# Transformer block with latent attention, mLSTM, a mixed-head layer and FFN

A Trainium2 kernel in raw Bass, and a series of changes to it. Each change is traced through the code, then its result is given.

Weights stream from HBM by the sync queue into a ring of NRAW = 4 raw units; ACT and DVE split each weight half of kind "w" into a high and a low part, and `proj` multiplies every tile as three matmuls that accumulate in one PSUM bank. Activations sit in SBUF as blocks of 256 token columns, and most scratch is carved by column number out of one buffer, AR, which successive phases use again. Python generators such as `proj` yield every few tiles, and `pipe` weaves those steps between the per-head stages of each attention-like part. `Queue` gives each engine one semaphore: `mark` adds one increment and returns a token, and `wait` makes an engine wait for that count. Dictionaries of tokens such as `free`, `tk_t` and `rdy` carry the read and write dependencies between engines.

## The inputs

The reference program's inputs, by name, type and shape:

~~~text
x: float32 [1, 256, 2048]
positions: int32 [1, 256]
mla_w_in: float32 [1, 2048, 3136]
mla_q_norm: float32 [1, 512]
mla_w_qb: float32 [1, 512, 3072]
mla_kv_norm: float32 [1, 512]
mla_w_kvb: float32 [1, 512, 4096]
mla_w_out: float32 [1, 2048, 2048]
ml_w_in: float32 [1, 2048, 8208]
ml_conv_w: float32 [1, 4, 2048]
ml_conv_b: float32 [1, 2048]
ml_gate_b: float32 [1, 16]
ml_head_norm: float32 [1, 2048]
ml_w_out: float32 [1, 2048, 2048]
ln_w: float32 [2, 2048]
ln_b: float32 [2, 2048]
w_in_2: float32 [1, 2048, 5400]
w_out_2: float32 [1, 2048, 2048]
norm_mix_2: float32 [1, 2048]
norm_ffn_2: float32 [1, 2048]
q_gain_2: float32 [1, 64]
k_gain_2: float32 [1, 64]
cmp_pos_2: float32 [1, 2, 32, 64]
cmp_w1_2: float32 [1, 2, 2048, 64]
cmp_w2_2: float32 [1, 2, 64, 64]
rel_table_2: float32 [32, 8]
conv_w_2: float32 [1, 3, 512]
sgu_w_2: float32 [1, 8, 128, 128]
sgu_b_2: float32 [1, 8, 128]
group_gain_2: float32 [1, 2048]
w_ffn_gate_2: float32 [1, 2048, 5632]
w_ffn_up_2: float32 [1, 2048, 5632]
w_ffn_down_2: float32 [1, 5632, 2048]
~~~

## The kernel

This version passes the check below. Parts that the changes do not touch are left out, as marked.

~~~python
from contextlib import ExitStack
import numpy as np
import concourse.bass as bass
from concourse import mybir
F32 = mybir.dt.float32
I32 = mybir.dt.int32
FR = mybir.dt.float32r
ALU = mybir.AluOpType
ACT = mybir.ActivationFunctionType
AX = mybir.AxisListType.X
T = 256
DM = 2048
NEG = -1.0e30
EPS = 1e-6
ALPHA = 4.0 ** 0.25
HCOLS = 1024
NRAW = 4
NW = 4
LAG = 1
FFN_HALF = 22
KO = 4
def tile_order(n_blocks, nk, ko):
    order = [(b, k) for k in range(nk) for b in range(ko)]
    return order + [(b, k) for b in range(ko, n_blocks) for k in range(nk)]
def weight_tiles():
    tiles = []
    def t_blocks(src, blocks, rows, ko=0, row0=0):
        for b, k in tile_order(len(blocks), rows // 128, ko):
            tiles.append((src, row0 + k * 128, blocks[b], "w"))
    def r(a, n):
        return list(range(a, a + n))
    t_blocks("mla_w_in", [r(128 * b, 128) for b in range(8)] + [r(1024, 64) * 2], DM, KO)
    t_blocks("mla_w_in", [r(1088 + 128 * b, 128) for b in range(16)], DM)
# ... lines 34 to 75 left out
def tile_width(t):
    return 128 if t[3] == "bd" else len(t[2])
# ... lines 78 to 89 left out
def mix_rows():
    rows = []
    for i in range(4):
        rows += list(range(64 * i, 64 * i + 64)) + list(range(64 * (4 + i), 64 * (4 + i) + 64))
    return np.array(list(range(512, 2048)) + rows)
PCOL = {}
# ... lines 96 to 101 left out
NP = _n
CCOL = {}
# ... lines 104 to 109 left out
NC_ = _n
def rel_bucket(n):
    n = np.maximum(n, 0)
    nf = np.maximum(n, 1).astype(np.float32)
    large = 16 + (np.log(nf / np.float32(16)) / np.float32(np.log(64.0)) * np.float32(16)).astype(np.int32)
    return np.where(n < 16, n, np.minimum(large, 31))
def constants():
    c = np.zeros((128, NC_), np.float32)
    def put(name, a):
        a = np.asarray(a, np.float32)
        o, w = CCOL[name]
        c[:a.shape[0], o:o + a.shape[1]] = a
# ... lines 122 to 143 left out
    put("invf", np.tile(f, 4)[:, None])
# ... lines 145 to 147 left out
    put("eps", np.tile([[1e-6, 1e-5, np.pi / 2, 0.0]], (128, 1)))
    return c, late
class Queue:
    def __init__(self, eng, sem):
        self.eng, self.sem, self.n, self.seen = eng, sem, 0, {}
    def wait(self, *toks):
        for t in toks:
            if t is None:
                continue
            if isinstance(t, list):
                self.wait(*t)
                continue
            s, v = t
            if self.seen.get(id(s), 0) < v:
                self.eng.wait_ge(s, v)
                self.seen[id(s)] = v
    def mark(self, ins):
        ins.then_inc(self.sem, 1)
        self.n += 1
        return (self.sem, self.n)
    def last(self):
        return (self.sem, self.n) if self.n else None
class Ahead(dict):
    def __init__(self, work, n):
        super().__init__()
        self.work, self.n, self.made = work, n, 0
    def __getitem__(self, k):
        while self.made <= k + self.n and next(self.work, "end") != "end":
            self.made += 1
        return super().__getitem__(k)
def build(nc, dr, out, dumps):
    with ExitStack() as ctx:
        def sem(name):
            return ctx.enter_context(nc.semaphore(name))
        top = [nc.sbuf_base + 31 & ~31]
        def sb(name, cols, dt=F32, at=None):
            if at is None:
                at = top[0]
                top[0] += -(-4 * cols // 32) * 32
            return nc.alloc_sbuf_tensor_at(name, [128, cols], dt, offset=at)
# ... lines 188 to 192 left out
        X = sb("X", 4096)
        xh0 = top[0]
        XH = sb("XH", 4096, FR)
        xl0 = top[0]
        XL = sb("XL", 4096, FR)
        raw = sb("raw", NRAW * 2 * HCOLS)
        WH = sb("WH", NW * HCOLS, FR)
        WL = sb("WL", NW * HCOLS, FR)
# ... lines 201 to 203 left out
        AR = sb("AR", 21504, at=a0_)
        def ar(o, n):
            return AR[:, o:o + n]
        def ar_r(name, o, n):
            return sb(name, n, FR, at=a0_ + 4 * o)
        bank = [ctx.enter_context(nc.psum_tensor(f"bank{i}", [128, 512], F32)) for i in range(8)]
        PE = Queue(nc.tensor, sem("s_pe"))
        DV = Queue(nc.vector, sem("s_dve"))
        AC = Queue(nc.scalar, sem("s_act"))
        SP = Queue(nc.sync, sem("s_sp"))
# ... lines 214 to 222 left out
        def V_(name, *a, w=(), **k):
            DV.wait(*w)
            return DV.mark(vec[name](*a, **k))
        def V(name, *a, w=(), **k):
            DV.wait(DV.last())
            return V_(name, *a, w=w, **k)
        def A_(out_, in_, func, w=(), **k):
            AC.wait(*w)
            return AC.mark(nc.scalar.activation(out_, in_, func, **k))
        def A(out_, in_, func, w=(), **k):
            AC.wait(AC.last())
            return A_(out_, in_, func, w=w, **k)
        def mm(o, lhsT, rhs, start, stop):
            return nc.tensor.matmul(o, lhsT, rhs, start=start, stop=stop)
        def P(name, rows=128):
            o, w = PCOL[name]
            return pv[0:rows, o:o + w]
        def C(name, rows=128):
            o, w = CCOL[name]
            return cst[0:rows, o:o + w]
        def blk(t, i, n=1):
            return t[:, i * T:(i + n) * T]
        def prev(d, i):
            return d[i] if i >= 0 else None
        def pipe(n, stages, filler=None, pieces=0, at=(0,)):
            slots, k, done = (n + len(stages) - 1) * len(at), 0, 0
            for step in range(n + len(stages) - 1):
                for s in range(len(stages) - 1, -1, -1):
                    if s in at:
                        k += 1
                        go(filler, pieces * k // slots - done)
                        done = pieces * k // slots
                    if 0 <= step - s < n:
                        stages[s](step - s)
        def then(*gens):
            for g in gens:
                yield from g
        def go(gen, n=None):
            while gen is not None and (n is None or n > 0):
                if next(gen, "end") == "end":
                    return
                n = None if n is None else n - 1
        tiles = weight_tiles()
        places, kinds = pack_tiles(tiles)
        n_units = len(kinds) // 2
        last_tile = {}
        for i, (hf, c) in enumerate(places):
            last_tile[hf] = i
        split_no, n_ = {}, 0
        for hf, kd in enumerate(kinds):
            if kd == "w":
                split_no[hf] = n_
                n_ += 1
        st = {"tile": 0, "split": 0, "loaded": -1}
        left = {u: [kd != "none" for kd in kinds[2 * u:2 * u + 2]].count(True) for u in range(n_units)}
        freed = {u: [] for u in range(n_units)}
        read_by_pe, split_done = {}, {}
        def raw_half(hf):
            o = (hf // 2 % NRAW) * 2 * HCOLS + (hf % 2) * HCOLS
            return raw[:, o:o + HCOLS]
        def landed(hf):
            u = hf // 2
            return (s_raw[u % NRAW], 16 * (u // NRAW + 1))
        def load(u):
            if u >= NRAW:
                SP.wait(freed[u - NRAW])
            o = (u % NRAW) * 2 * HCOLS
            nc.sync.dma_start(raw[:, o:o + 2 * HCOLS], dr["W"][u]).then_inc(s_raw[u % NRAW], 16)
            st["loaded"] = u
        def raw_read(hf, tok):
            u = hf // 2
            left[u] -= 1
            freed[u].append(tok)
            if left[u] == 0 and u + NRAW < n_units:
                load(u + NRAW)
        def pump():
            while st["split"] < len(kinds):
                hf = st["split"]
                if kinds[hf] != "w":
                    st["split"] += 1
                    continue
                i = split_no[hf]
                if hf // 2 > st["loaded"] or (i >= NW and i - NW + LAG not in read_by_pe):
                    return
                o = (i % NW) * HCOLS
                wh, wl = WH[:, o:o + HCOLS], WL[:, o:o + HCOLS]
                free_ = read_by_pe[i - NW] if i >= NW else None
                t = A_(wh, raw_half(hf), ACT.Copy, w=[landed(hf), free_])
                split_done[hf] = V_("tt", wl, raw_half(hf), wh.bitcast(F32), ALU.subtract, w=[t, landed(hf), free_])
                st["split"] += 1
                raw_read(hf, split_done[hf])
        def take():
            i = st["tile"]
            st["tile"] += 1
            hf, c = places[i]
            w = tile_width(tiles[i])
            if kinds[hf] == "w":
                PE.wait(split_done[hf])
                o = (split_no[hf] % NW) * HCOLS + c
                return WH[:, o:o + w], WL[:, o:o + w]
            PE.wait(landed(hf))
            return raw_half(hf)[:, c:c + w]
        def used(ins):
            i = st["tile"] - 1
            hf = places[i][0]
            if last_tile[hf] != i:
                return None
            t = PE.mark(ins)
            if kinds[hf] == "w":
                read_by_pe[split_no[hf]] = t
            else:
                raw_read(hf, t)
            pump()
            return t
        free = {i: None for i in range(8)}
        BIG = [0, 1, 2]
        turn = [0]
        def next_bank():
            b = BIG[turn[0] % len(BIG)]
            turn[0] += 1
            PE.wait(free[b])
            return b
        def mul(o, wt, xh, xl, first, last):
            wh, wl = wt
            o = o[0:wh.shape[1], :]
            mm(o, wh, xh, first, False)
            mm(o, wh, xl, False, False)
            return mm(o, wl, xh, False, last)
        def proj(n_blocks, xh, xl, nk, evac, ko=0, rdy=None, pre=None):
            last = {}
            kb = [0, 1, 2, 3]
            at = {}
            for n, k in tile_order(n_blocks, nk, ko):
                if k == 0:
                    if n < ko:
                        at[n] = kb[n]
                        PE.wait(free[kb[n]])
                    else:
                        at[n] = next_bank()
                if rdy is not None:
                    PE.wait(rdy[k])
                wt = take()
                ins = mul(bank[at[n]][:, 0:T], wt, blk(xh, k), blk(xl, k), k == 0, k == nk - 1)
                t = used(ins)
                if k == nk - 1:
                    last[n] = t or PE.mark(ins)
                    if n == ko - 1 and pre is not None:
                        pre()
                    if n >= ko:
                        free[at[n]] = evac(n, bank[at[n]][:, 0:T], last[n])
                    elif n == ko - 1:
                        for m in range(ko):
                            free[at[m]] = evac(m, bank[at[m]][:, 0:T], last[m])
                if k % 4 == 3:
                    yield
        def proj_tm(n_blocks, xh, xl, nk, width, evac, every=4):
            for n in range(n_blocks):
                bs = [next_bank(), next_bank()]
                for k in range(nk):
                    wh, wl = take()
                    for tb in range(2):
                        o = bank[bs[tb]][:, 0:width]
                        s = slice(k * T + tb * 128, k * T + (tb + 1) * 128)
                        mm(o, xh[:, s], wh, k == 0, False)
                        mm(o, xh[:, s], wl, False, False)
                        ins = mm(o, xl[:, s], wh, False, k == nk - 1)
                    t = used(ins)
                    if k % every == every - 1 and k < nk - 1:
                        yield
                tk = t or PE.mark(ins)
                for tb in range(2):
                    free[bs[tb]] = evac(n, tb, bank[bs[tb]], tk)
                yield
        ones = C("ones")
        ident = C("ident")
        def total(src, w, n=1, b=4):
            PE.wait(free[b], *w)
            for k in range(n):
                ins = mm(bank[b][:, 0:T], ones, src[:, k * T:(k + 1) * T], k == 0, k == n - 1)
            return PE.mark(ins)
        def rstd(dst, src, n, eps_col, w=()):
            o = CCOL["eps"][0] + eps_col
            rows = dst.shape[0]
            A(dst, src, ACT.Ln, scale=1.0 / n, bias=cst[0:rows, o:o + 1], w=w)
            return A(dst, dst, ACT.Exp, scale=-0.5)
        def halves(src, hi, lo, w=(), scale=None):
            if scale is None:
                t = A_(hi, src, ACT.Copy, w=w)
                return V_("tt", lo, src, hi.bitcast(F32), ALU.subtract, w=[t])
            t = A_(hi, src, ACT.Copy, scale=scale, w=w)
            return V_("stt", lo, src, scale, hi.bitcast(F32), ALU.mult, ALU.subtract, w=[t])
        def scaled_halves(src, gains, rs, hi, lo, t):
            th, out_ = {}, []
            for i in range(5):
                if i < 4:
                    t2 = V_("stt", blk(src, i), blk(src, i), gains[:, i:i + 1], rs, ALU.mult, ALU.mult, w=[t])
                    th[i] = A_(blk(hi, i), blk(src, i), ACT.Copy, w=[t2])
                if i > 0:
                    out_.append(V_("tt", blk(lo, i - 1), blk(src, i - 1), blk(hi, i - 1).bitcast(F32),
                                   ALU.subtract, w=[th[i - 1]]))
            return out_
        dump_n = [0]
        def dump(name, ap):
            if name in dumps:
                nc.scalar.wait_ge(DV.sem, DV.n)
                nc.scalar.wait_ge(AC.sem, AC.n)
                nc.scalar.dma_start(dumps[name], ap).then_inc(s_out, 16)
                dump_n[0] += 1
                nc.scalar.wait_ge(s_out, 16 * dump_n[0])
                t = AC.mark(nc.scalar.activation(small[:, 63:64], cst[:, 0:1], ACT.Copy))
                DV.wait(t)
                PE.wait(t)
        for q in range(4):
            nc.sync.dma_start(X[:, q * 1024:(q + 1) * 1024], dr["x"][:, q * 1024:(q + 1) * 1024]).then_inc(s_x[q], 16)
            if q == 0:
                load(0)
        posi = sb("posi", T, I32, at=a0_ + 4 * 19456)
        for u in range(1, NRAW):
            load(u)
        nc.scalar.dma_start(posi[:, :], dr["pos"][0:1, :].broadcast_to([128, T])).then_inc(s_pos, 16)
        nc.scalar.dma_start(pv[:, :], dr["pv"][:, :]).then_inc(s_pv, 16)
        nc.scalar.dma_start(cst[:, :], dr["cst"][:, :]).then_inc(s_cst, 16)
        t_cst, t_pv = (s_cst, 16), (s_pv, 16)
        rdy = {}
        for q in range(4):
            s = slice(q * 1024, (q + 1) * 1024)
            t = halves(X[:, s], XH[:, s], XL[:, s], w=[(s_x[q], 16)])
            if q == 0:
                pump()
            for k in range(4 * q, 4 * q + 4):
                rdy[k] = t
        Vt, Z = ar(0, 4096), ar(4096, 4096)
        CH, CL, KH, KL = (ar_r(n, 8192 + 1024 * i, 1024) for i, n in enumerate(("CH", "CL", "KH", "KL")))
        qr = [ar(12288, 1024), ar(13312, 1024)]
        krm = ar(14336, 2048)
        cos, sin = ar(16384, 256), ar(16640, 256)
        Pm = [ar(16896 + 384 * i, 384) for i in range(2)]
        PT = [ar(17664 + 384 * i, 384) for i in range(2)]
        gt = [ar(18432 + 256 * i, 256) for i in range(2)]
        rt = [ar(18944 + 256 * i, 256) for i in range(2)]
        posf, ang, tmp = ar(19712, 256), ar(19968, 256), ar(20224, 256)
        rsx, rsy = ar(20480, 256), ar(20736, 256)
        ko_ = ar(20992, 512)
        qn = sb("QN", 4096, at=xh0)
        kn = sb("KN", 4096, at=xl0)
        cq, ckv, sqc, krT, kr12 = ar(0, 1024), ar(1024, 1024), ar(2048, 1024), AR[0:64, 3072:3328], ar(3328, 512)
        def ev_c(n, ps, tk):
            if n == 8:
                return V_("copy", krT, ps[0:64, :], w=[tk])
            return V_("copy", (cq if n < 4 else ckv)[:, n % 4 * T:(n % 4 + 1) * T], ps, w=[tk])
        cp_ = proj(9, XH, XL, 16, ev_c, ko=KO, rdy=rdy)
        go(cp_, 20)
        DV.wait(t_cst, t_pv)
# ... lines 476 to 500 left out
        def ev_zm(n, ps, tk):
            if raw_z[0] == n:
                raw_z[0] += 1
                return A_(blk(Z, n), ps, ACT.Copy, w=[tk])
            return A_(blk(Z, n), ps, ACT.Silu, w=[tk])
# ... lines 506 to 571 left out
        def st_scores(h):
            while h // 4 not in t_grp:
                go(gen, 1)
            S = bank[3 + h % 2]
# ... lines 576 to 585 left out
        def st_max(h):
            S, m = bank[3 + h % 2], mx[h % 2]
            V_("red", m[:, 0:1], S[:, 0:128], AX, ALU.max, w=[tk_s[h], prev(tk_e, h - 2)])
            V_("red", m[:, 1:2], S[:, 128:384], AX, ALU.max)
            tk_n[h] = V("ts", m, m, -sc, None, ALU.mult)
        def st_exp(h):
            S, m = bank[3 + h % 2], mx[h % 2]
            A_(Pm[h % 2][:, 0:128], S[:, 0:128], ACT.Exp, scale=sc, bias=m[:, 0:1], accum_out=ss[h % 2][:, 0:1],
               w=[tk_n[h], prev(tk_t, h - 2), prev(tk_r, h - 2)])
            tk_e[h] = A_(Pm[h % 2][:, 128:384], S[:, 128:384], ACT.Exp, scale=sc, bias=m[:, 1:2],
                         accum_out=ss[h % 2][:, 1:2])
            free[3 + h % 2] = tk_e[h]
        def st_norm(h):
            s, p = ss[h % 2], Pm[h % 2]
            V_("recip", s, s, w=[tk_e[h]])
            V("ts", p[:, 0:128], p[:, 0:128], s[:, 0:1], None, ALU.mult)
            tk_r[h] = V_("ts", p[:, 128:384], p[:, 128:384], s[:, 1:2], None, ALU.mult)
        def st_turn(h):
            b, p = bank[5 + h % 2], Pm[h % 2]
            PE.wait(free[5 + h % 2], tk_r[h])
            for j in range(3):
                ins = nc.tensor.transpose(b[:, 128 * j:128 * j + 128], p[:, 128 * j:128 * j + 128], ident)
            tk_t[h] = PE.mark(ins)
        def st_copy(h):
            tk_c[h] = free[5 + h % 2] = A_(PT[h % 2], bank[5 + h % 2][:, 0:384], ACT.Copy,
                                           w=[tk_t[h], prev(tk_o, h - 2)])
        def st_pv(h):
            PE.wait(tk_c[h], free[7])
            mm(bank[7][:, 0:T], Vt[:, h * 128:(h + 1) * 128], PT[h % 2][:, 0:256], True, False)
            tk_o[h] = PE.mark(mm(bank[7][:, 128:T], Vt[:, 2048 + h * 128:2048 + (h + 1) * 128],
                                 PT[h % 2][:, 256:384], False, True))
        def st_gate(h):
            tk_g[h] = free[7] = V_("tt", gt[h % 2], bank[7][:, 0:T], blk(Z, h), ALU.mult,
                                   w=[tk_o[h], prev(tk_h, h - 2), t_z])
            rdy[h] = halves(gt[h % 2], blk(XH, h), blk(XL, h), w=[tk_g[h], tk_o[h]])
            tk_h[h] = rdy[h]
# ... lines 622 to 627 left out
        def ev_res(D):
            def ev(n, ps, tk):
                t = V_("stt", blk(D, n), blk(X, n), ALPHA, ps, ALU.mult, ALU.add, w=[tk])
                if n == 0:
                    V("copy", acc[:, :], blk(D, 0))
                else:
                    V("tt", acc[:, :], acc[:, :], blk(D, n), ALU.add)
                return t
            return ev
        def layer_norm(layer, D, SQ, gain, after=None):
            tk = total(acc, [DV.last()])
            V("ts", mu[:, :], bank[4][:, 0:T], -1.0 / DM, None, ALU.mult, w=[tk])
            free[4] = DV.last()
            nc.scalar.preload_act_table_set("natural_log_exp_and_others")
            toks = []
            m3_ = mu[:, :].rearrange("p (o t) -> p o t", o=1).broadcast_to([128, 4, T])
            for q in range(4):
                s = slice(q * 1024, (q + 1) * 1024)
                d4 = D[:, s].rearrange("p (c t) -> p c t", c=4)
                t = V_("tt", d4, d4, m3_, ALU.add, w=[DV.last()] if q == 0 else [])
                toks.append(A_(SQ[:, s], D[:, s], ACT.Square, w=[t]))
            t = V_("tt", SQ[:, 2048:3072], SQ[:, 2048:3072], SQ[:, 3072:4096], ALU.add, w=[toks[3]])
            toks[2] = t
            PE.wait(free[4])
            for k in range(12):
                PE.wait(toks[k // 4])
                ins = mm(bank[4][:, 0:T], ones, blk(SQ, k), k == 0, k == 11)
            tk = PE.mark(ins)
            t_r = free[4] = rstd(mu[:, :], bank[4][:, 0:T], DM, 0, w=[tk, DV.last()])
            ow, ob = PCOL["ln_w"][0] + 16 * layer, PCOL["ln_b"][0] + 16 * layer
            AC.wait(PE.last())
            def chunks():
                th = {}
                for k in range(18):
                    if k < 16:
                        t2 = V_("stt", blk(D, k), blk(D, k), pv[:, ow + k:ow + k + 1], mu[:, :], ALU.mult,
                                ALU.mult, w=[t_r])
                        A_(blk(X, k), blk(D, k), ACT.Identity, bias=pv[:, ob + k:ob + k + 1], w=[t2])
                        if gain is None:
                            th[k] = A_(blk(XH, k), blk(D, k), ACT.Identity, bias=pv[:, ob + k:ob + k + 1])
                        else:
                            og = PCOL[gain][0]
                            th[k] = A(blk(XH, k), blk(X, k), ACT.Copy, scale=pv[:, og + k:og + k + 1])
                    j = k - 2
                    if j >= 0:
                        hi = blk(XH, j).bitcast(F32)
                        if gain is None:
                            ready[j] = V_("tt", blk(XL, j), blk(X, j), hi, ALU.subtract, w=[th[j]])
                        else:
                            ready[j] = V_("stt", blk(XL, j), blk(X, j), pv[:, og + j:og + j + 1], hi, ALU.mult,
                                          ALU.subtract, w=[th[j]])
                        if after is not None:
                            after(j, th[j])
                    if k != 1:
                        yield
            ready = Ahead(chunks(), 2)
            return ready
        go(proj(16, XH, XL, 16, ev_res(ar(0, 4096)), ko=KO, rdy=rdy))
        rdy = layer_norm(0, ar(0, 4096), ar(4096, 4096), None)
        QK, Vm, O, HN = ar(0, 4096), ar(4096, 4096), ar(8192, 4096), ar(12288, 4096)
        E8 = AR[0:8, 15360:16384]
        GR = AR[0:8, 20992:21504]
        AC.wait(DV.last())
        nc.scalar.dma_start(E8, dr["late"][0:8, 766:1790]).then_inc(s_E, 16)
        ocw, ocb = PCOL["conv_w"][0], PCOL["conv_b"][0]
        def ev_conv(n, ps, tk):
            y = blk(QK, n)
            cw = lambda i: pv[:, ocw + 16 * i + n:ocw + 16 * i + n + 1]
            V_("ts", y, ps, cw(3), pv[:, ocb + n:ocb + n + 1], ALU.mult, ALU.add, w=[tk])
            for s in (1, 2, 3):
                t = V("stt", y[:, s:T], ps[:, 0:T - s], cw(3 - s), y[:, s:T], ALU.mult, ALU.add)
            A_(y, y, ACT.Silu, w=[t])
            return t
# ... lines 701 to 704 left out
        def ev_gates(n, ps, tk):
            V_("ts", ip, ps[0:8, :], pv[0:8, oib:oib + 1], None, ALU.add, w=[tk])
            return V_("ts", fp, ps[32:40, :], pv[0:8, ofb:ofb + 1], None, ALU.add)
# ... lines 708 to 740 left out
        mC = C("mC")
        def m0(h):
            PE.wait(free[3], t_gr, (s_E, 16))
            t0[h] = PE.mark(mm(bank[3][:, 0:512], E8[:, 128 * h:128 * (h + 1)], GR, True, True))
        def m1(h):
            D = Dt[h % 2]
# ... lines 747 to 755 left out
            free[3] = t4[h]
        def m3(h):
            t3[h] = free[4] = V_("stt", At[h % 2], bank[4][:, 0:384], dk, Dt[h % 2], ALU.mult, ALU.mult,
                                 w=[t1[h], t4[h], prev(t5, h - 2)])
        def m4(h):
            N, a = bank[5 + h % 2], At[h % 2]
            PE.wait(t3[h], free[5 + h % 2], free[7])
# ... lines 763 to 767 left out
            t5[h] = PE.mark(mm(bank[7][:, 128:T], ones, a[:, 256:384], False, True))
        def m5(h):
            r, hv = rcp[h % 2], HN[:, 512 * h:512 * (h + 1)]
            V_("tt", r, bank[7][:, 0:T], cap[h % 4], ALU.max, w=[t5[h]])
            t6[h] = free[7] = V("stt", r, bank[7][:, 0:T], -1.0, r, ALU.mult, ALU.max)
            V("recip", r, r)
            free[5 + h % 2] = V("tt", hv.rearrange("p (c t) -> p c t", c=2),
                                bank[5 + h % 2][:, :].rearrange("p (c t) -> p c t", c=2),
                                r.rearrange("p (o t) -> p o t", o=1).broadcast_to([128, 2, T]), ALU.mult)
            t7[h] = A_(sqh[h % 2], hv, ACT.Square, w=[DV.last(), prev(t8, h - 2)])
        def m6(h):
            PE.wait(t7[h], free[2])
            mm(bank[2][:, 0:T], ones, sqh[h % 2][:, 0:T], True, False)
            t8[h] = PE.mark(mm(bank[2][:, 0:T], ones, sqh[h % 2][:, T:2 * T], False, True))
        def m7(h):
            t = free[2] = rstd(rsh[h % 2], bank[2][:, 0:T], 256, 0, w=[t8[h], DV.last()])
            on = PCOL["head_norm"][0] + 2 * h
            for c in range(2):
                hb = HN[:, 512 * h + c * T:512 * h + (c + 1) * T]
                V_("stt", hb, hb, pv[:, on + c:on + c + 1], rsh[h % 2], ALU.mult, ALU.mult, w=[t])
        def ev_o(n, ps, tk):
            t = A_(blk(O, n), ps, ACT.Exp, scale=-1.0, w=[tk])
            V_("ts", blk(O, n), blk(O, n), 1.0, None, ALU.add, w=[t])
            V("recip", blk(O, n), blk(O, n))
            return t
        BIG[:] = [0, 1]
        op_ = proj(16, XH, XL, 16, ev_o)
        DV.wait(PE.last())
        pipe(8, [m0, m1, m3, m4, m5, m6, m7], op_, 64, (0, 1, 4, 6))
        go(op_)
        BIG[:] = [0, 1, 2]
        dump("HN", HN)
        dump("O", O)
        HH, HL = ar_r("HH", 0, 4096), ar_r("HL", 4096, 4096)
        ez = [ar(16384 + 256 * i, 256) for i in range(3)]
        hz = [ar(17152 + 256 * i, 256) for i in range(3)]
        rdy, tq = {}, {}
        def ev_z(n, ps, tk):
            e, h_ = ez[n % 3], hz[n % 3]
            r = A_(e, ps, ACT.Silu, w=[tk, prev(tq, n - 3)])
            tq[n] = V_("tt", e, e, blk(O, n), ALU.mult, w=[r])
            t = V("tt", h_, e, blk(HN, n), ALU.mult)
            rdy[n] = halves(h_, blk(HH, n), blk(HL, n), w=[t])
            return r
# ... lines 812 to 816 left out
        MIX = ar(0, 4096)
        QZ, RAW, BT, VSW, DVt, DQ, DK = (ar(4096, 2048), ar(6144, 2048), ar(8192, 2048), ar(10240, 512),
                                         ar(10752, 1024), ar(11776, 2048), ar(13824, 1024))
        WK = 14848
# ... lines 821 to 824 left out
        SQ2, SQ3, t_sq, t_rs = ar(12288, 1024), ar(13312, 1024), {}, {}
        def squares(j, tok):
            if j % 4 < 3:
                return
# ... lines 829 to 848 left out
        BR = ar(WK, 2048)
        def band_out():
            AC.wait(t_rs[0])
            nc.scalar.dma_start(hot[0:32, :], dr["late"][:, 0:766]).then_inc(s_oh, 16)
            PE.wait((s_oh, 16), free[5])
            tk = PE.mark(mm(bank[5][0:8, 0:383], P("table", 32), hot[0:32, 0:383], True, True))
            t = free[5] = V("tt", rv, bank[5][0:8, 0:383], hot[0:8, 383:766], ALU.add, w=[tk, (s_oh, 16)])
            SP.wait(t)
            nc.sync.dma_start(dr["rv"][:, :], rv).then_inc(s_rv, 16)
        def band_in():
            SP.wait((s_rv, 16))
            DV.wait((s_rv, 16))
            band = bass.AP(dr["rv"].tensor, 0, [[1, 128], [383, 8], [1, 256]])
            nc.sync.dma_start(BR.rearrange("p (h k) -> p h k", h=8), band).then_inc(s_bt, 16)
        def band_turn():
            PE.wait((s_bt, 16))
            for i in range(4):
# ... lines 866 to 868 left out
                free[b] = V_("copy", BT[:, 512 * i:512 * (i + 1)], bank[b][:, :], w=[tk])
        p1_ = proj(8, XH, XL, 16, lambda n, ps, tk: V_("tt", blk(RAW, n), ps, rsP, ALU.mult, w=[tk]),
                   ko=KO, rdy=rdy, pre=pre_rs)
        go(p1_, 16)
        band_out()
        go(p1_, 8)
        band_in()
        go(p1_)
        PE.wait(t_rs[0], free[7])
        nc.tensor.transpose(bank[7][:, 0:128], rsP[:, 0:128], ident)
        tk = PE.mark(nc.tensor.transpose(bank[7][:, 128:256], rsP[:, 128:256], ident))
        free[7] = t_rst = V("copy", rsT, bank[7][:, 0:256:128], w=[tk])
        AC.wait(t_rst)
        def ev_vsw(n, tb, ps, tk):
            V_("ts", VSW[:, tb * 256:(tb + 1) * 256], ps[:, 0:256], rsT[:, tb:tb + 1], None, ALU.mult, w=[tk])
            return V_("ts", GA[:, tb * 24:(tb + 1) * 24], ps[:, 256:280], rsT[:, tb:tb + 1], None, ALU.mult)
        pvs = proj_tm(1, XH, XL, 16, 280, ev_vsw)
        go(pvs, 2)
        band_turn()
        go(pvs)
        A(GA, GA, ACT.Exp, scale=-1.0, w=[DV.last()])
        V("ts", GA, GA, 1.0, None, ALU.add, w=[AC.last()])
        V("recip", GA, GA)
        gx3 = GX.rearrange("p (h s) -> p h s", s=6)
        ga3 = [GA[:, tb * 24:(tb + 1) * 24].rearrange("p (h s) -> p h s", s=3) for tb in range(2)]
        for tb, c in ((1, 0), (0, 2)):
            for j in range(2):
                V("copy", gx3[:, :, c + j], ga3[tb][:, :, 1 + j])
        V("copy", gx3[:, :, 4], ga3[1][:, :, 0])
        orv = CCOL["rowv"][0]
        V("ts", gx3[:, :, 5], ga3[0][:, :, 0], cst[:, orv:orv + 1], None, ALU.mult)
        obones = C("bones")
        ksn, kwn = blk(RAW, 6), blk(RAW, 7)
        sq6, rs6 = ar(WK + 3072, 512), ar(WK + 3584, 512)
        V("memset", QZ, 0.0)
        V("memset", DQ, 0.0, w=[(s_rv, 16), PE.last()])
        zb = [ar(WK + 2048, 480), ar(WK + 2560, 480)]
        for i in range(2):
            src = blk(RAW, 4 + i)
            win = bass.AP(src.tensor, src.offset, [list(src.ap[0]), [1, 32], [16, 15]])
            opos = PCOL["cmp_pos"][0] + 32 * i
            posb = pv[:, opos:opos + 32].rearrange("p (l o) -> p l o", o=1).broadcast_to([128, 32, 15])
            V("tt", zb[i].rearrange("p (l n) -> p l n", l=32), win, posb, ALU.add, w=[PE.last()])
        t_zb = DV.last()
        def ev_d(n, ps, tk):
            if n >= 4:
                return V_("tt", DK[:, (n - 4) * T:(n - 3) * T], ps, rsP, ALU.mult, w=[tk])
            for half in range(2):
                sl = slice(64 * half, 64 * half + 64)
                h = 2 * n + half
                r = V_("tt", DQ[sl, h * T:(h + 1) * T], ps[sl, :], rsP[sl, :], ALU.mult, w=[tk])
            return r
        tk_cmp = {}
        def d_and_cmp():
            for b in range(8):
                yield from proj(1, XH, XL, 16, lambda n, ps, tk: ev_d(b, ps, tk))
                PE.wait(t_zb, free[3])
                i = b // 4
                for l in range(8 * b % 32, 8 * b % 32 + 8):
                    ins = mm(bank[3][:, 16 * i:16 * i + 15], take(), zb[i][:, 15 * l:15 * l + 15], l == 0, l == 31)
                    tu = used(ins)
                tk_cmp[b] = tu or PE.mark(ins)
        dp = d_and_cmp()
        tt_ = None
        for pr in (0, 2, 6):
            t = A(sq6, RAW[:, pr * T:(pr + 2) * T], ACT.Square, w=[tt_, DV.last()])
            go(dp, 3)
            PE.wait(t, free[7])
            tt_ = PE.mark(mm(bank[7][:, :], obones, sq6, True, True))
            t = free[7] = rstd(rs6, bank[7][:, :], 64, 0, w=[tt_, DV.last()])
            go(dp, 3)
            for j in range(2):
                n = pr + j
                src = blk(RAW, n)
                if n < 4:
                    og = PCOL["q_gain"][0]
                    for g in range(2):
                        sl = slice(64 * g, 64 * g + 64)
                        V_("stt", QZ[sl, (n + 4 * g) * T:(n + 4 * g + 1) * T], src[sl, :], pv[sl, og:og + 1],
                           rs6[sl, j * T:(j + 1) * T], ALU.mult, ALU.mult, w=[t])
                else:
# ... lines 950 to 977 left out
        def ev_u(n, ps, tk):
            return V_("tt", U_[:, n * T:(n + 1) * T], ps, rsP, ALU.mult, w=[tk])
        def ev_cv(n, tb, ps, tk):
            return A_(CV[:, tb * 512:(tb + 1) * 512], ps[:, :], ACT.Copy, scale=rsT[:, tb:tb + 1], w=[tk])
        def spatial_gating():
# ... lines 983 to 1010 left out
            for j in range(4):
                b = next_bank()
                PE.wait(t)
                for c in range(2):
                    ins = mm(bank[b][:, c * 256:(c + 1) * 256], CV[:, c * 512 + j * 128:c * 512 + (j + 1) * 128],
                             sgw[:, j * 256:(j + 1) * 256], True, True)
                tk = PE.mark(ins)
                ps3 = bank[b][:, :].rearrange("p (c q) -> p c q", c=2)
                m = blk(MIX, 4 + j)
                d3 = m.rearrange("p (c q) -> p c q", c=2)
                for half in range(2):
                    sl = slice(64 * half, 64 * half + 64)
                    bias = sgb[sl, 128 * j:128 * (j + 1)].rearrange("p (o q) -> p o q", o=1)
                    free[b] = V_("tt", d3[sl], ps3[sl, :, 128 * half:128 * half + 128],
                                 bias.broadcast_to([64, 2, 128]), ALU.add, w=[tk])
                V("tt", m, m, U_[:, j * T:(j + 1) * T], ALU.mult)
                go(bp, 1)
                yield
        bg, ztmp = RAW[:, 0:1024], blk(RAW, 4)
        o2 = PCOL["conv2"][0]
        def ev_b(n, ps, tk):
            j = n % 4
# ... lines 1033 to 1038 left out
            V("tt", ztmp, ztmp, y, ALU.mult)
            cw = lambda i: pv[:, o2 + 4 * i + j:o2 + 4 * i + j + 1]
            V("ts", y, ztmp, cw(2), None, ALU.mult)
            V("stt", y[:, 1:T], ztmp[:, 0:T - 1], cw(1), y[:, 1:T], ALU.mult, ALU.add)
            V("stt", y[:, 2:T], ztmp[:, 0:T - 2], cw(0), y[:, 2:T], ALU.mult, ALU.add)
# ... lines 1044 to 1047 left out
        def gating_projections():
            yield from proj(4, XH, XL, 16, ev_u)
            yield from proj_tm(1, XH, XL, 16, 512, ev_cv, 1)
            while next(bp, "end") != "end":
                yield
# ... lines 1053 to 1058 left out
        def d0(h):
            S = bank[3 + h % 2]
            PE.wait(free[3 + h % 2], t_d)
            q, k = blk(DQ, h), blk(DK, h // 2)
            mm(S[:, 0:256], k[:, 0:128], q, True, True)
            g1[h] = PE.mark(mm(S[:, 256:384], k[:, 128:256], q[:, 128:256], True, True))
        def d1(h):
            S, z, e = bank[3 + h % 2], zA[h % 4], eA[h % 2]
            A_(z, S[:, 0:384], ACT.Copy, scale=ds, w=[g1[h]])
            free[3 + h % 2] = A_(e, S[:, 0:384], ACT.Abs, scale=ds, w=[prev(g3, h - 2)])
            A(e, e, ACT.Exp, scale=-1.0)
            g2[h] = A(e, e, ACT.Ln, bias=ones[:, 0:1])
        def d2(h):
            z, e, l = zA[h % 4], eA[h % 2], lA[h % 4]
            V_("stt", e, z, 0.0, e, ALU.max, ALU.add, w=[g2[h]])
            V("tt", z, z, e, ALU.subtract)
            g3[h] = V_("stt", l, e, -1.0, mS, ALU.mult, ALU.mult, w=[prev(g5, h - 4)])
# ... lines 1076 to 1081 left out
        def d4(h):
            z, a = zA[h % 4], lA[h % 4]
            free[5] = V_("tt", z, z, bank[5][:, 0:384], ALU.add, w=[g4[h]])
            t = A_(a, z, ACT.Exp, w=[DV.last()])
            g6[h] = V_("tt", a, a, mS, ALU.mult, w=[t])
# ... lines 1087 to 1093 left out
        def d6(h):
            sl = slice(64 * (h % 2), 64 * (h % 2) + 64)
            free[6 + h % 2] = V_("copy", MIX[sl, (8 + h // 2) * T:(9 + h // 2) * T], bank[6 + h % 2][sl, 0:256],
                                 w=[g5[h]])
# ... lines 1098 to 1104 left out
        SX = [ar(WK + 1024 * i, 512) for i in range(4)]
        SY = [ar(WK + 1024 * i + 512, 256) for i in range(4)]
        SC = [ar(WK + 1024 * i + 768, 32) for i in range(4)]
        PA = [ar(11776 + 768 * i, 768) for i in range(2)]
        PC = [AR[0:15, 13824 + 256 * i:13824 + 256 * (i + 1)] for i in range(2)]
# ... lines 1110 to 1112 left out
        def seg(h):
            i = h % 4
            return [SX[i][:, 0:256], SX[i][:, 256:512], SY[i][:, 0:128], SY[i][:, 128:256],
                    SC[i][:, 0:15], SC[i][:, 16:23]]
# ... lines 1117 to 1144 left out
        def a2(h):
            i = h % 4
            for s, ap in enumerate(seg(h)):
                n3[h] = A_(ap, ap, ACT.Exp, bias=nm[i][:, s:s + 1], accum_out=sm[i][:, s:s + 1], w=[n2[h]])
# ... lines 1149 to 1181 left out
        def a7(h):
            g = h // 4
            sl = slice(64 * g, 64 * g + 64)
            free[7] = V_("copy", MIX[sl, (12 + h % 4) * T:(13 + h % 4) * T], bank[7][sl, 0:256], w=[n6[h]])
            if h >= 4:
                gn3[h - 4] = A_(blk(CV, h - 4), blk(MIX, 8 + h), ACT.Square, w=[free[7], DV.last(), PE.last()])
        rdy = {}
        gn3 = {}
        def group_norm(g):
            og = PCOL["group_gain"][0]
            sq = U_ if g < 3 else CV
            ac_, rs_ = ar(10752 + 512 * (g % 2), 256), ar(11008 + 512 * (g % 2), 256)
            b = next_bank() if g < 3 else 4
            if g < 3:
                t = A_(sq, MIX[:, g * 1024:(g + 1) * 1024], ACT.Square, w=[DV.last(), PE.last()])
                t = V_("red", ac_, sq.rearrange("p (c t) -> p t c", c=4), AX, ALU.add, w=[t])
                yield
                tk = total(ac_, [t], 1, b)
            else:
                tk = total(sq, [gn3[j] for j in range(4)], 4, b)
            t = free[b] = rstd(rs_, bank[b][:, 0:T], 512, 0, w=[tk, DV.last()])
            q = slice(g * 1024, (g + 1) * 1024)
            for i, t in enumerate(scaled_halves(MIX[:, q], pv[:, og + 4 * g:og + 4 * g + 4], rs_, XH[:, q],
                                                XL[:, q], t)):
                rdy[4 * g + i] = t
            yield
        FH, FL = ar_r("FH", 11264, 4096), ar_r("FL", 15360, 4096)
        sqx = [ar(19456 + 256 * i, 256) for i in range(2)]
        rsF = ar(21248, 256)
        onf = PCOL["norm_ffn"][0]
        tsx, rdf = {}, {}
        def ev_x3(n, ps, tk):
            r = V_("tt", blk(X, n), blk(X, n), ps, ALU.add, w=[tk])
            A_(sqx[n % 2], blk(X, n), ACT.Square, w=[r, prev(tsx, n - 2)])
            t = AC.last()
            rdf[n] = halves(blk(X, n), blk(FH, n), blk(FL, n), scale=pv[:, onf + n:onf + n + 1])
            if n == 0:
                tsx[n] = V("copy", acc[:, :], sqx[0], w=[t])
# ... lines 1220 to 1242 left out
        def pre_rf():
            tk = total(acc, [tsx[15]])
            free[4] = t = rstd(rsF, bank[4][:, 0:T], DM, 0, w=[tk])
            DV.wait(t)
            nc.scalar.preload_act_table(ACT.Silu)
        NB = FFN_HALF
        AH, AL = ar_r("AH", 0, NB * T), ar_r("AL", NB * T, NB * T)
# ... lines 1250 to 1266 left out
        OUT = ar(11264, 4096)
# ... lines 1268 to 1289 left out
def pack(inputs):
# ... lines 1291 to 1293 left out
    W = np.zeros((len(kinds) // 2, 128, 2 * HCOLS), np.float32)
# ... lines 1295 to 1312 left out
    def put(name, a):
        o, n = PCOL[name]
        pvec[:a.shape[0], o:o + a.shape[1]] = a
    def fm(a):
        return a.reshape(-1, 128).T
# ... lines 1318 to 1344 left out
DUMPS = {}
def kernel(**inputs):
# ... lines 1347 to 1351 left out
    for name, a in arrays.items():
        dr[name] = nc.dram_tensor("in_" + name, a.shape, I32 if name == "pos" else F32, kind="ExternalInput").ap()
    dr["rv"] = nc.dram_tensor("rv", (8, 383), F32, kind="Internal").ap()
    out = nc.dram_tensor("out_0", (128, 4096), F32, kind="ExternalOutput").ap()
    dumps = {k: nc.dram_tensor("dump_" + k, s, F32, kind="ExternalOutput").ap() for k, s in DUMPS.items()}
# ... lines 1357 to 1361 left out
~~~

## The check

Each version is built for the chip and then run in the instruction-level simulator with its race detector on. The run must end, and the outputs must be finite and agree with the reference within bounds. A version can fail by a data race (a PSUM bank conflict among them), a semaphore race, a deadlock, NaN or inf, wrong values, a read of memory that it has not written, or a refusal by the build. The simulator fills memory that was never written with NaN and refuses most reads of bytes that still belong to an earlier tile.

## Change 1, to the kernel above

This one passes the check and is taken as given; some later changes start from it.

~~~diff
--- before.py
+++ after.py
@@ -456,7 +456,7 @@
         qr = [ar(12288, 1024), ar(13312, 1024)]
         krm = ar(14336, 2048)
         cos, sin = ar(16384, 256), ar(16640, 256)
-        Pm = [ar(16896 + 384 * i, 384) for i in range(2)]
+        Pm = [ar(o, 384) for o in (16896, 17280, 19712, 20096)]
         PT = [ar(17664 + 384 * i, 384) for i in range(2)]
         gt = [ar(18432 + 256 * i, 256) for i in range(2)]
         rt = [ar(18944 + 256 * i, 256) for i in range(2)]
@@ -590,18 +590,18 @@
             tk_n[h] = V("ts", m, m, -sc, None, ALU.mult)
         def st_exp(h):
             S, m = bank[3 + h % 2], mx[h % 2]
-            A_(Pm[h % 2][:, 0:128], S[:, 0:128], ACT.Exp, scale=sc, bias=m[:, 0:1], accum_out=ss[h % 2][:, 0:1],
-               w=[tk_n[h], prev(tk_t, h - 2), prev(tk_r, h - 2)])
-            tk_e[h] = A_(Pm[h % 2][:, 128:384], S[:, 128:384], ACT.Exp, scale=sc, bias=m[:, 1:2],
+            A_(Pm[h % 4][:, 0:128], S[:, 0:128], ACT.Exp, scale=sc, bias=m[:, 0:1], accum_out=ss[h % 2][:, 0:1],
+               w=[tk_n[h], prev(tk_t, h - 4), prev(tk_r, h - 2)])
+            tk_e[h] = A_(Pm[h % 4][:, 128:384], S[:, 128:384], ACT.Exp, scale=sc, bias=m[:, 1:2],
                          accum_out=ss[h % 2][:, 1:2])
             free[3 + h % 2] = tk_e[h]
         def st_norm(h):
-            s, p = ss[h % 2], Pm[h % 2]
+            s, p = ss[h % 2], Pm[h % 4]
             V_("recip", s, s, w=[tk_e[h]])
             V("ts", p[:, 0:128], p[:, 0:128], s[:, 0:1], None, ALU.mult)
             tk_r[h] = V_("ts", p[:, 128:384], p[:, 128:384], s[:, 1:2], None, ALU.mult)
         def st_turn(h):
-            b, p = bank[5 + h % 2], Pm[h % 2]
+            b, p = bank[5 + h % 2], Pm[h % 4]
             PE.wait(free[5 + h % 2], tk_r[h])
             for j in range(3):
                 ins = nc.tensor.transpose(b[:, 128 * j:128 * j + 128], p[:, 128 * j:128 * j + 128], ident)
@@ -680,7 +680,7 @@
                             after(j, th[j])
                     if k != 1:
                         yield
-            ready = Ahead(chunks(), 2)
+            ready = Ahead(chunks(), 4)
             return ready
         go(proj(16, XH, XL, 16, ev_res(ar(0, 4096)), ko=KO, rdy=rdy))
         rdy = layer_norm(0, ar(0, 4096), ar(4096, 4096), None)
@@ -872,7 +872,10 @@
         go(p1_, 16)
         band_out()
         go(p1_, 8)
+        V_("memset", QZ, 0.0)
         band_in()
+        go(p1_, 8)
+        V_("memset", DQ, 0.0)
         go(p1_)
         PE.wait(t_rs[0], free[7])
         nc.tensor.transpose(bank[7][:, 0:128], rsP[:, 0:128], ident)
@@ -900,16 +903,6 @@
         obones = C("bones")
         ksn, kwn = blk(RAW, 6), blk(RAW, 7)
         sq6, rs6 = ar(WK + 3072, 512), ar(WK + 3584, 512)
-        V("memset", QZ, 0.0)
-        V("memset", DQ, 0.0, w=[(s_rv, 16), PE.last()])
-        zb = [ar(WK + 2048, 480), ar(WK + 2560, 480)]
-        for i in range(2):
-            src = blk(RAW, 4 + i)
-            win = bass.AP(src.tensor, src.offset, [list(src.ap[0]), [1, 32], [16, 15]])
-            opos = PCOL["cmp_pos"][0] + 32 * i
-            posb = pv[:, opos:opos + 32].rearrange("p (l o) -> p l o", o=1).broadcast_to([128, 32, 15])
-            V("tt", zb[i].rearrange("p (l n) -> p l n", l=32), win, posb, ALU.add, w=[PE.last()])
-        t_zb = DV.last()
         def ev_d(n, ps, tk):
             if n >= 4:
                 return V_("tt", DK[:, (n - 4) * T:(n - 3) * T], ps, rsP, ALU.mult, w=[tk])
@@ -930,6 +923,15 @@
                 tk_cmp[b] = tu or PE.mark(ins)
         dp = d_and_cmp()
         tt_ = None
+        go(dp, 1)
+        zb = [ar(WK + 2048, 480), ar(WK + 2560, 480)]
+        for i in range(2):
+            src = blk(RAW, 4 + i)
+            win = bass.AP(src.tensor, src.offset, [list(src.ap[0]), [1, 32], [16, 15]])
+            opos = PCOL["cmp_pos"][0] + 32 * i
+            posb = pv[:, opos:opos + 32].rearrange("p (l o) -> p l o", o=1).broadcast_to([128, 32, 15])
+            V("tt", zb[i].rearrange("p (l n) -> p l n", l=32), win, posb, ALU.add, w=[PE.last()])
+        t_zb = DV.last()
         for pr in (0, 2, 6):
             t = A(sq6, RAW[:, pr * T:(pr + 2) * T], ACT.Square, w=[tt_, DV.last()])
             go(dp, 3)
~~~

## Change 2, on top of change 1

~~~diff
--- before.py
+++ after.py
@@ -786,15 +786,24 @@
                 hb = HN[:, 512 * h + c * T:512 * h + (c + 1) * T]
                 V_("stt", hb, hb, pv[:, on + c:on + c + 1], rsh[h % 2], ALU.mult, ALU.mult, w=[t])
         def ev_o(n, ps, tk):
-            t = A_(blk(O, n), ps, ACT.Exp, scale=-1.0, w=[tk])
-            V_("ts", blk(O, n), blk(O, n), 1.0, None, ALU.add, w=[t])
-            V("recip", blk(O, n), blk(O, n))
-            return t
+            o, e = blk(O, n), eo[n % 2]
+            A_(e, ps, ACT.Abs, w=[tk, prev(t_eo, n - 2)])
+            r = A_(o, ps, ACT.Copy)
+            A(e, e, ACT.Exp, scale=-1.0)
+            t = A(e, e, ACT.Ln, bias=ones[:, 0:1])
+            t_eo[n] = V_("stt", o, o, 0.0, e, ALU.min, ALU.subtract, w=[t])
+            if n % 4 == 3 and n > 4:
+                end_o(n - 7)
+            return r
+        def end_o(n):
+            A_(O[:, n * T:(n + 4) * T], O[:, n * T:(n + 4) * T], ACT.Exp, w=[t_eo[n + 3]])
+        eo, t_eo = [mu, acc], {}
         BIG[:] = [0, 1]
         op_ = proj(16, XH, XL, 16, ev_o)
         DV.wait(PE.last())
-        pipe(8, [m0, m1, m3, m4, m5, m6, m7], op_, 64, (0, 1, 4, 6))
+        pipe(8, [m0, m1, m3, m4, m5, m6, m7], op_, 64, (0, 1, 3, 5))
         go(op_)
+        end_o(12)
         BIG[:] = [0, 1, 2]
         dump("HN", HN)
         dump("O", O)
@@ -903,6 +912,16 @@
         obones = C("bones")
         ksn, kwn = blk(RAW, 6), blk(RAW, 7)
         sq6, rs6 = ar(WK + 3072, 512), ar(WK + 3584, 512)
+        V("memset", QZ, 0.0)
+        V("memset", DQ, 0.0, w=[(s_rv, 16), PE.last()])
+        zb = [ar(WK + 2048, 480), ar(WK + 2560, 480)]
+        for i in range(2):
+            src = blk(RAW, 4 + i)
+            win = bass.AP(src.tensor, src.offset, [list(src.ap[0]), [1, 32], [16, 15]])
+            opos = PCOL["cmp_pos"][0] + 32 * i
+            posb = pv[:, opos:opos + 32].rearrange("p (l o) -> p l o", o=1).broadcast_to([128, 32, 15])
+            V("tt", zb[i].rearrange("p (l n) -> p l n", l=32), win, posb, ALU.add, w=[PE.last()])
+        t_zb = DV.last()
         def ev_d(n, ps, tk):
             if n >= 4:
                 return V_("tt", DK[:, (n - 4) * T:(n - 3) * T], ps, rsP, ALU.mult, w=[tk])
@@ -923,15 +942,6 @@
                 tk_cmp[b] = tu or PE.mark(ins)
         dp = d_and_cmp()
         tt_ = None
-        go(dp, 1)
-        zb = [ar(WK + 2048, 480), ar(WK + 2560, 480)]
-        for i in range(2):
-            src = blk(RAW, 4 + i)
-            win = bass.AP(src.tensor, src.offset, [list(src.ap[0]), [1, 32], [16, 15]])
-            opos = PCOL["cmp_pos"][0] + 32 * i
-            posb = pv[:, opos:opos + 32].rearrange("p (l o) -> p l o", o=1).broadcast_to([128, 32, 15])
-            V("tt", zb[i].rearrange("p (l n) -> p l n", l=32), win, posb, ALU.add, w=[PE.last()])
-        t_zb = DV.last()
         for pr in (0, 2, 6):
             t = A(sq6, RAW[:, pr * T:(pr + 2) * T], ACT.Square, w=[tt_, DV.last()])
             go(dp, 3)
~~~

The change computes O as the exponential of a log-sigmoid using mu and acc as scratch, shifts the filler slots of that pipe, and places QZ and DQ memsets and zb ahead of ev_d. Two things are to be checked: whether mu and acc hold no live value while ev_o writes them, and whether end_o handles each O block once, after its t_eo and before ev_z reads it.

`layer_norm` fills `mu` through `rstd`, and the `stt` of each chunk reads it; ACT waits on that `stt` (`w=[t2]`) before writing `blk(X, k)`. `op_` multiplies all 16 blocks of `XH` with no `rdy`, so for the passing kernel to be right every chunk must be issued by then. PE read `acc` in `total(acc, [DV.last()])`, and `rstd` made ACT wait for a later PE token. The next `ev_res` opens `acc` with a copy and the next `layer_norm` overwrites `mu`, and no printed line before them reads either, so both old values are dead. Inside `ev_o`, slot `n % 2` is rewritten only after `prev(t_eo, n - 2)`.

`ev_o` calls `end_o` at n = 7, 11 and 15 with 0, 4 and 8, and `end_o(12)` follows `go(op_)`: blocks 0–3, 4–7, 8–11 and 12–15, once each. The wait on `t_eo[n + 3]` covers its four `stt`, because the Trainium skill's PSUM page calls the DVE and ACT queues strict FIFO. `ev_z` reads `blk(O, n)` after `r`, an ACT count above that of `end_o(12)`. The memsets rewrite zeros already set during `p1_`.

Verdict: it passes the check.

Result: the version passed the check.

## Change 3, on top of change 1

~~~diff
--- before.py
+++ after.py
@@ -16,6 +16,7 @@
 HCOLS = 1024
 NRAW = 4
 NW = 4
+DEFER = 3
 LAG = 1
 FFN_HALF = 22
 KO = 4
@@ -276,7 +277,7 @@
         st = {"tile": 0, "split": 0, "loaded": -1}
         left = {u: [kd != "none" for kd in kinds[2 * u:2 * u + 2]].count(True) for u in range(n_units)}
         freed = {u: [] for u in range(n_units)}
-        read_by_pe, split_done = {}, {}
+        read_by_pe, split_done, half_split = {}, {}, []
         def raw_half(hf):
             o = (hf // 2 % NRAW) * 2 * HCOLS + (hf % 2) * HCOLS
             return raw[:, o:o + HCOLS]
@@ -308,15 +309,22 @@
                 wh, wl = WH[:, o:o + HCOLS], WL[:, o:o + HCOLS]
                 free_ = read_by_pe[i - NW] if i >= NW else None
                 t = A_(wh, raw_half(hf), ACT.Copy, w=[landed(hf), free_])
+                half_split.append((st["tile"], hf, wh, wl, t, free_))
+                st["split"] += 1
+        def end_splits(n):
+            while half_split and st["tile"] - half_split[0][0] >= n:
+                _, hf, wh, wl, t, free_ = half_split.pop(0)
                 split_done[hf] = V_("tt", wl, raw_half(hf), wh.bitcast(F32), ALU.subtract, w=[t, landed(hf), free_])
-                st["split"] += 1
                 raw_read(hf, split_done[hf])
         def take():
             i = st["tile"]
             st["tile"] += 1
             hf, c = places[i]
             w = tile_width(tiles[i])
+            end_splits(DEFER)
             if kinds[hf] == "w":
+                if hf not in split_done:
+                    end_splits(0)
                 PE.wait(split_done[hf])
                 o = (split_no[hf] % NW) * HCOLS + c
                 return WH[:, o:o + w], WL[:, o:o + w]
@@ -337,9 +345,14 @@
         free = {i: None for i in range(8)}
         BIG = [0, 1, 2]
         turn = [0]
+        busy = set()
+        def freed_by(b, tok):
+            free[b] = tok
+            busy.discard(b)
         def next_bank():
-            b = BIG[turn[0] % len(BIG)]
+            b = next(b for i in range(3) if (b := BIG[(turn[0] + i) % len(BIG)]) not in busy)
             turn[0] += 1
+            busy.add(b)
             PE.wait(free[b])
             return b
         def mul(o, wt, xh, xl, first, last):
@@ -349,6 +362,7 @@
             mm(o, wh, xl, False, False)
             return mm(o, wl, xh, False, last)
         def proj(n_blocks, xh, xl, nk, evac, ko=0, rdy=None, pre=None):
+            due = []
             last = {}
             kb = [0, 1, 2, 3]
             at = {}
@@ -369,10 +383,14 @@
                     if n == ko - 1 and pre is not None:
                         pre()
                     if n >= ko:
-                        free[at[n]] = evac(n, bank[at[n]][:, 0:T], last[n])
+                        due.append(n)
                     elif n == ko - 1:
                         for m in range(ko):
-                            free[at[m]] = evac(m, bank[at[m]][:, 0:T], last[m])
+                            freed_by(at[m], evac(m, bank[at[m]][:, 0:T], last[m]))
+                if due and (due[0] < n and k == 3 or n == n_blocks - 1 and k == nk - 1):
+                    while due:
+                        m = due.pop(0)
+                        freed_by(at[m], evac(m, bank[at[m]][:, 0:T], last[m]))
                 if k % 4 == 3:
                     yield
         def proj_tm(n_blocks, xh, xl, nk, width, evac, every=4):
@@ -391,7 +409,7 @@
                         yield
                 tk = t or PE.mark(ins)
                 for tb in range(2):
-                    free[bs[tb]] = evac(n, tb, bank[bs[tb]], tk)
+                    freed_by(bs[tb], evac(n, tb, bank[bs[tb]], tk))
                 yield
         ones = C("ones")
         ident = C("ident")
@@ -449,6 +467,7 @@
             t = halves(X[:, s], XH[:, s], XL[:, s], w=[(s_x[q], 16)])
             if q == 0:
                 pump()
+                end_splits(0)
             for k in range(4 * q, 4 * q + 4):
                 rdy[k] = t
         Vt, Z = ar(0, 4096), ar(4096, 4096)
@@ -872,10 +891,7 @@
         go(p1_, 16)
         band_out()
         go(p1_, 8)
-        V_("memset", QZ, 0.0)
         band_in()
-        go(p1_, 8)
-        V_("memset", DQ, 0.0)
         go(p1_)
         PE.wait(t_rs[0], free[7])
         nc.tensor.transpose(bank[7][:, 0:128], rsP[:, 0:128], ident)
@@ -913,14 +929,18 @@
             return r
         tk_cmp = {}
         def d_and_cmp():
+            g = proj(8, XH, XL, 16, ev_d)
             for b in range(8):
-                yield from proj(1, XH, XL, 16, lambda n, ps, tk: ev_d(b, ps, tk))
+                for _ in range(4):
+                    next(g)
+                    yield
                 PE.wait(t_zb, free[3])
                 i = b // 4
                 for l in range(8 * b % 32, 8 * b % 32 + 8):
                     ins = mm(bank[3][:, 16 * i:16 * i + 15], take(), zb[i][:, 15 * l:15 * l + 15], l == 0, l == 31)
                     tu = used(ins)
                 tk_cmp[b] = tu or PE.mark(ins)
+            go(g)
         dp = d_and_cmp()
         tt_ = None
         go(dp, 1)
@@ -1025,6 +1045,7 @@
                     bias = sgb[sl, 128 * j:128 * (j + 1)].rearrange("p (o q) -> p o q", o=1)
                     free[b] = V_("tt", d3[sl], ps3[sl, :, 128 * half:128 * half + 128],
                                  bias.broadcast_to([64, 2, 128]), ALU.add, w=[tk])
+                freed_by(b, free[b])
                 V("tt", m, m, U_[:, j * T:(j + 1) * T], ALU.mult)
                 go(bp, 1)
                 yield
@@ -1201,7 +1222,8 @@
                 tk = total(ac_, [t], 1, b)
             else:
                 tk = total(sq, [gn3[j] for j in range(4)], 4, b)
-            t = free[b] = rstd(rs_, bank[b][:, 0:T], 512, 0, w=[tk, DV.last()])
+            t = rstd(rs_, bank[b][:, 0:T], 512, 0, w=[tk, DV.last()])
+            freed_by(b, t)
             q = slice(g * 1024, (g + 1) * 1024)
             for i, t in enumerate(scaled_halves(MIX[:, q], pv[:, og + 4 * g:og + 4 * g + 4], rs_, XH[:, q],
                                                 XL[:, q], t)):
~~~

The change defers weight-split subtractions and proj evacuations, tracks taken banks in busy, runs d_and_cmp on one eight-block proj, and removes the QZ and DQ memsets from the p1_ stretch. Two things are to be checked: whether next_bank always finds a bank outside busy whose evacuation is recorded in free, and whether the parts of QZ and DQ that no evacuation writes are zero when the matmuls read them.

A `proj` block with n >= ko takes its bank at k = 0 from `next_bank`, which adds it to `busy`; once finished, it stays in `due` at most until k = 3 of the next block, or is evacuated at once if it is the last. One `proj` therefore holds at most a single bank when it asks for another, which leaves one even with `BIG` at `[0, 1]`. `freed_by` stores the token in `free` before it discards the bank, so a bank that `next_bank` gave out leaves `busy` with its evacuation recorded.

The version it starts from clears `QZ` and `DQ` only in the `p1_` stretch, and both memsets go. `QZ` is columns 4096–6143. The `stt` on `QZ[sl, ...]` fills partitions 0–63 of blocks 0–3 and 64–127 of blocks 4–7. The other 64 partitions of each block lie under `HL`, a separate tensor on columns 4096–8191 that `ev_z` filled. A matmul over a `QZ` block contracts all 128 partitions, so it reads through `AR` bytes that no printed line has written since, and that still belong to `HL`.

`ev_d` also leaves half of each `DQ` block, but `O` and `HN` there were written through `AR`, so that read gives stale values without a refusal.

Verdict: it reads memory that it has not written, or goes out of bounds.

Result: the version read memory that it had not written, or went out of bounds.

~~~text
RuntimeError: Attempt to read data for sbuf tensor AR_59 (id: 16) accessed memory that's potentially conflicting with
  - HL_8009 (line 188, 
~~~

## Change 4, on top of change 2

~~~diff
--- before.py
+++ after.py
@@ -456,7 +456,7 @@
         qr = [ar(12288, 1024), ar(13312, 1024)]
         krm = ar(14336, 2048)
         cos, sin = ar(16384, 256), ar(16640, 256)
-        Pm = [ar(o, 384) for o in (16896, 17280, 19712, 20096)]
+        Pm = [ar(16896 + 384 * i, 384) for i in range(2)]
         PT = [ar(17664 + 384 * i, 384) for i in range(2)]
         gt = [ar(18432 + 256 * i, 256) for i in range(2)]
         rt = [ar(18944 + 256 * i, 256) for i in range(2)]
@@ -590,18 +590,18 @@
             tk_n[h] = V("ts", m, m, -sc, None, ALU.mult)
         def st_exp(h):
             S, m = bank[3 + h % 2], mx[h % 2]
-            A_(Pm[h % 4][:, 0:128], S[:, 0:128], ACT.Exp, scale=sc, bias=m[:, 0:1], accum_out=ss[h % 2][:, 0:1],
-               w=[tk_n[h], prev(tk_t, h - 4), prev(tk_r, h - 2)])
-            tk_e[h] = A_(Pm[h % 4][:, 128:384], S[:, 128:384], ACT.Exp, scale=sc, bias=m[:, 1:2],
+            A_(Pm[h % 2][:, 0:128], S[:, 0:128], ACT.Exp, scale=sc, bias=m[:, 0:1], accum_out=ss[h % 2][:, 0:1],
+               w=[tk_n[h], prev(tk_t, h - 2), prev(tk_r, h - 2)])
+            tk_e[h] = A_(Pm[h % 2][:, 128:384], S[:, 128:384], ACT.Exp, scale=sc, bias=m[:, 1:2],
                          accum_out=ss[h % 2][:, 1:2])
             free[3 + h % 2] = tk_e[h]
         def st_norm(h):
-            s, p = ss[h % 2], Pm[h % 4]
+            s, p = ss[h % 2], Pm[h % 2]
             V_("recip", s, s, w=[tk_e[h]])
             V("ts", p[:, 0:128], p[:, 0:128], s[:, 0:1], None, ALU.mult)
             tk_r[h] = V_("ts", p[:, 128:384], p[:, 128:384], s[:, 1:2], None, ALU.mult)
         def st_turn(h):
-            b, p = bank[5 + h % 2], Pm[h % 4]
+            b, p = bank[5 + h % 2], Pm[h % 2]
             PE.wait(free[5 + h % 2], tk_r[h])
             for j in range(3):
                 ins = nc.tensor.transpose(b[:, 128 * j:128 * j + 128], p[:, 128 * j:128 * j + 128], ident)
@@ -680,7 +680,7 @@
                             after(j, th[j])
                     if k != 1:
                         yield
-            ready = Ahead(chunks(), 4)
+            ready = Ahead(chunks(), 2)
             return ready
         go(proj(16, XH, XL, 16, ev_res(ar(0, 4096)), ko=KO, rdy=rdy))
         rdy = layer_norm(0, ar(0, 4096), ar(4096, 4096), None)
~~~

The change returns Pm to two slots indexed by h % 2, with st_exp waiting on tk_t of head h - 2, and sets the Ahead distance back to 2. Two things are to be checked: whether each Pm slot is rewritten only after the transposes of head h - 2 have read it, and whether Ahead with distance 2 has produced ready[k] whenever it is asked for.

The slots are columns 16896–17279 and 17280–17663, and `PT` starts at 17664. ACT writes slot `h % 2` in `st_exp`, DVE scales it in `st_norm` after `tk_e[h]`, and PE reads it in `st_turn` after `tk_r[h]`. `tk_t[h]` marks the third transpose; the Trainium skill's TensorE page has matmuls complete in program order, so the token covers all three reads. `st_exp` waits `prev(tk_t, h - 2)`, and `prev` indexes the dictionary, so an absent token would stop the build instead of dropping the wait. Each slot is rewritten after its readers.

`chunks` yields at k = 0 and 2 to 17, which makes 17 steps. After m steps, with m at least 2, iterations up to k = m have run, and `ready[j]` is set at iteration j + 2, so `ready[m - 2]` exists. `__getitem__(k)` advances until `made` is k + 3, which sets `ready[k + 1]`. For k = 15 the generator ends at 17 steps, and iteration 17 has set `ready[15]`. Every request finds its token.

Verdict: it passes the check.

Result: the version passed the check.
